# A change to a kernel

A Trainium2 kernel in raw Bass for eight cores. Each change is traced through the code before it is run; then its result is given, and at the end why.

## The inputs

From the reference program:

~~~python
D_MODEL = 1024
BATCH = 8
SEQ = 2048
DEPTH = 2
N_A_LAYERS = DEPTH // 2
N_B_LAYERS = DEPTH - N_A_LAYERS
EPS = 1e-5
SSM_EXPAND = 2
SSM_INNER = SSM_EXPAND * D_MODEL
SSM_HEAD_DIM = 64
SSM_HEADS = SSM_INNER // SSM_HEAD_DIM
SSM_GROUPS = 8
SSM_STATE = 128
SSM_CONV = 4
SSM_CHUNK = 256
SSM_CONV_DIM = SSM_INNER + 2 * SSM_GROUPS * SSM_STATE
SSM_PROJ = 2 * SSM_INNER + 2 * SSM_GROUPS * SSM_STATE + SSM_HEADS
ATT_HEAD_DIM = 64
ATT_Q_HEADS = D_MODEL // ATT_HEAD_DIM
ATT_KV_HEADS = 4
ATT_GROUP = ATT_Q_HEADS // ATT_KV_HEADS
WINDOW = 128
ROPE_THETA = 10000.0
FFN_DIM = 2816
FFN_CONV = 3
kernel_name = "yoco_mamba2_swa_sink_convffn"
def setup_inputs(seed: int = 0) -> dict:
    key = jax.random.key(seed)
    ks = jax.random.split(key, 32)
    qkv_dim = ATT_KV_HEADS * ATT_HEAD_DIM
    q_dim = ATT_Q_HEADS * ATT_HEAD_DIM
    x = jax.random.normal(ks[0], (BATCH, SEQ, D_MODEL), jnp.float32)
    positions = (jnp.arange(SEQ, dtype=jnp.int32)[None, :]
                 + jax.random.randint(ks[1], (BATCH, 1), 0, 4096, dtype=jnp.int32))
    dt0 = jnp.exp(jax.random.uniform(ks[6], (N_A_LAYERS, SSM_HEADS), jnp.float32,
                                     minval=math.log(1e-3), maxval=math.log(1e-1)))
    return {
        "x": x,
        "positions": positions,
        "a_norm": _gain(ks[2], (N_A_LAYERS, D_MODEL)),
        "a_in_proj": _dense(ks[3], (N_A_LAYERS, D_MODEL, SSM_PROJ), D_MODEL),
        "a_conv_w": jax.random.normal(ks[4], (N_A_LAYERS, SSM_CONV, SSM_CONV_DIM), jnp.float32) * (SSM_CONV ** -0.5),
        "a_conv_b": _small(ks[5], (N_A_LAYERS, SSM_CONV_DIM)),
        "a_dt_bias": dt0 + jnp.log(-jnp.expm1(-dt0)),
        "a_A_log": jnp.log(jax.random.uniform(ks[7], (N_A_LAYERS, SSM_HEADS), jnp.float32, minval=1.0, maxval=16.0)),
        "a_D": 1.0 + 0.1 * jax.random.normal(ks[8], (N_A_LAYERS, SSM_HEADS), jnp.float32),
        "a_gnorm": _gain(ks[9], (N_A_LAYERS, SSM_INNER)),
        "a_out_proj": _dense(ks[10], (N_A_LAYERS, SSM_INNER, D_MODEL), SSM_INNER),
        "kv_norm": _gain(ks[11], (D_MODEL,)),
        "w_kv": _dense(ks[12], (D_MODEL, 2 * qkv_dim), D_MODEL),
        "b_kv": _small(ks[13], (2 * qkv_dim,)),
        "k_norm": _gain(ks[14], (ATT_HEAD_DIM,)),
        "b_norm": _gain(ks[15], (N_B_LAYERS, D_MODEL)),
        "w_q": _dense(ks[16], (N_B_LAYERS, D_MODEL, q_dim), D_MODEL),
        "b_q": _small(ks[17], (N_B_LAYERS, q_dim)),
        "q_norm": _gain(ks[18], (N_B_LAYERS, ATT_HEAD_DIM)),
        "sinks": jax.random.normal(ks[19], (N_B_LAYERS, ATT_Q_HEADS), jnp.float32),
        "w_o": _dense(ks[20], (N_B_LAYERS, q_dim, D_MODEL), q_dim),
        "b_o": _small(ks[21], (N_B_LAYERS, D_MODEL)),
        "f_norm": _gain(ks[22], (DEPTH, D_MODEL)),
        "f_w_in": _dense(ks[23], (DEPTH, D_MODEL, 2 * FFN_DIM), D_MODEL),
        "f_conv_w": jax.random.normal(ks[24], (DEPTH, FFN_CONV, FFN_DIM), jnp.float32) * (FFN_CONV ** -0.5),
        "f_conv_b": _small(ks[25], (DEPTH, FFN_DIM)),
        "f_w_down": _dense(ks[26], (DEPTH, FFN_DIM, D_MODEL), FFN_DIM),
    }
~~~

## The kernel

This version passes the check below. Parts that the changes do not touch are left out, as marked.

~~~python
import math
from contextlib import ExitStack
import numpy as np
import ml_dtypes
import concourse.bass as bass
import concourse.mybir as mybir
from concourse.bass_utils import run_bass_kernel_spmd
F32 = mybir.dt.float32
BF16 = mybir.dt.bfloat16
I32 = mybir.dt.int32
AF = mybir.ActivationFunctionType
OP = mybir.AluOpType
DT_SIZE = {F32: 4, BF16: 2, I32: 4}
T = 2048
D = 1024
TB = 512
NBLK = T // TB
EPS = 1e-5
SSM_INNER = 2048
NHEAD = 32
FFN = 2816
NFC = FFN // 128
SAME_ENGINE_SYNC = True
SLOT = 16 * 128
M_TILES = [("dt",)] + [("in", g, k) for g in range(8) for k in range(3)] + [("outp", oc) for oc in range(8)]
F_GATE = {}
F_VAL = {}
_FIN = []
for _j in range(0, 4, 2):
    _FIN.append((("g", _j), ("g", _j + 1)))
for _j in range(NFC - 4):
    _FIN.append((("v", _j), ("g", _j + 4)))
for _j in range(NFC - 4, NFC, 2):
    _FIN.append((("v", _j), ("v", _j + 1)))
for _n, _pair in enumerate(_FIN):
    for _k, (_kind, _j) in enumerate(_pair):
        (F_GATE if _kind == "g" else F_VAL)[_j] = (("fin", _n), 8 * _k)
def _ffn_tiles(l):
    return [("fin", l, n) for n in range(NFC)] + [("fdn", l, n) for n in range(11)]
F_TILES = (_ffn_tiles(0) + [("wk",), ("wv",)] + [("wq", n) for n in range(4)] + [("wo", n) for n in range(4)] + _ffn_tiles(1))
NTILE = len(M_TILES) + len(F_TILES)
def _cst_layout():
    lay = {}
    off = 0
    def add(name, n):
        nonlocal off
        lay[name] = (off, n)
        off += n
    for nm in ["a_norm", "f_norm0", "f_norm1", "kv_norm", "b_norm"]:
# ... lines 50 to 71 left out
CST, NCST = _cst_layout()
CM = {"ident": (0, 128), "ones": (128, 128), "bd64": (256, 128), "perm": (384, 128),
      "mcur": (512, 128), "mprev": (640, 128), "m3": (768, 32), "um": (800, 512), "negp": (1312, 4096)}
NCM = 1312 + 4096
CF = {"identf": (0, 128), "sel127": (128, 128)}
NCF = 256
def _fm(v, nch):
    return np.ascontiguousarray(np.asarray(v, np.float32).reshape(nch, 128).T)
def _host_consts(inp):
    cst = np.zeros((128, NCST), np.float32)
    def put(name, arr):
        o, n = CST[name]
        cst[:, o:o + n] = np.asarray(arr, np.float32).reshape(128, n)
# ... lines 85 to 94 left out
    v[:96] = np.tile(inp["a_dt_bias"][0], 3)
    put("dtb3", v)
    v = np.zeros(128, np.float32)
    v[:96] = np.tile(inp["a_A_log"][0], 3)
# ... lines 99 to 116 left out
    half = 32
    inv_freq = (np.float32(10000.0) ** (-np.arange(half, dtype=np.float32) / np.float32(half))).astype(np.float32)
    put("invf", inv_freq[p % 32])
    put("sgn", np.where((p % 64) < 32, -1.0, 1.0))
# ... lines 121 to 127 left out
    put("bv", np.tile(inp["b_kv"][256:512][None, :], (128, 1)))
# ... lines 129 to 139 left out
    mprev = np.where(kk > qq, 0.0, -30000.0)
    cm[:, 512:640] = mcur
    cm[:, 640:768] = mprev
    o3 = CM["m3"][0]
    on = CM["negp"][0]
    ou = CM["um"][0]
    for h in range(32):
        for grp in range(3):
            cm[32 * grp + h, o3 + h] = 1.0
            cm[32 * grp + h, on + h * 128:on + (h + 1) * 128] = -1.0
    ue = (-54, -18, 18, 54)
    ve = (34, -2, -38, -74)
    for r in range(32):
        for q in range(4):
            cm[96 + r, ou + 4 * r + q:ou + 512:128] = 2.0 ** ue[q]
            cm[96 + r, on + 4 * r + q:on + 4096:128] = -(2.0 ** ve[q])
        for l in range(4 * r):
            cm[96 + r, on + l:on + 4096:128] = -(2.0 ** 70)
    cmb = cm.astype(ml_dtypes.bfloat16)
    cf = np.zeros((128, NCF), np.float32)
    cf[:, 0:128] = np.eye(128)
    cf[127, 128:256] = 1.0
    return cst, cmb, cf
class Op:
    __slots__ = ("eng", "fn", "deps", "signal", "count", "semkey", "inc", "idx", "grp")
class Builder:
    ENGS = ["pe", "act", "dve", "pool", "sp"]
    def __init__(self):
        self.nc = bass.Bass("TRN2", target_bir_lowering=False, dynamic_dma_scratch_size=4096)
        self.ops = {e: [] for e in self.ENGS}
        self.all_ops = []
        self.recs = {}
        self.dma_count = {}
        self.stack = ExitStack()
        self.rowbytes = {}
    def sb(self, name, shape, dt):
        name = "sb_" + name
        t = self.stack.enter_context(self.nc.sbuf_tensor(name, list(shape), dt))
        self.rowbytes[name] = int(np.prod(shape[1:])) * DT_SIZE[dt]
        return t
    def psum(self, name, shape, dt):
        name = "ps_" + name
        t = self.stack.enter_context(self.nc.psum_tensor(name, list(shape), dt))
        self.rowbytes[name] = int(np.prod(shape[1:])) * DT_SIZE[dt]
        return t
    def rect(self, ap):
        name = ap.tensor.name
        if name not in self.rowbytes:
            return None
        rb = self.rowbytes[name]
        esz = DT_SIZE[ap.dtype]
        offb = int(ap.offset) * esz
        p0 = offb // rb
        b0 = offb % rb
        dims = ap.ap
        npart = dims[0][1]
        ext = 0
        for st, n in dims[1:]:
            ext += (n - 1) * abs(st)
        b1 = b0 + (ext + 1) * esz
        ivs = None
        if name.startswith("ps_"):
            b0 = (b0 // 2048) * 2048
            b1 = ((b1 + 2047) // 2048) * 2048
        else:
            fd = [(abs(st), n) for st, n in dims[1:] if n > 1]
            if all(st > 0 for st, n in fd):
                if not fd:
                    ivs = ((b0, b0 + esz),)
                elif fd[-1][0] == 1:
                    cnt = 1
                    for st, n in fd[:-1]:
                        cnt *= n
                    if cnt <= 64:
                        starts = [0]
                        for st, n in fd[:-1]:
                            starts = [s0 + k * st for s0 in starts for k in range(n)]
                        run = fd[-1][1] * esz
                        raw = sorted((b0 + s0 * esz, b0 + s0 * esz + run) for s0 in starts)
                        merged = [list(raw[0])]
                        for lo_, hi_ in raw[1:]:
                            if lo_ <= merged[-1][1]:
                                merged[-1][1] = max(merged[-1][1], hi_)
                            else:
                                merged.append([lo_, hi_])
                        ivs = tuple((a, b_) for a, b_ in merged)
        return (name, p0, p0 + npart, b0, b1, ivs)
    @staticmethod
    def _ivs_overlap(a, b):
        i = j = 0
        while i < len(a) and j < len(b):
            if a[i][0] < b[j][1] and b[j][0] < a[i][1]:
                return True
            if a[i][1] <= b[j][1]:
                i += 1
            else:
                j += 1
        return False
    def _deps_for(self, op, reads, writes):
        deps = set()
        for is_w, aps in ((False, reads), (True, writes)):
            for ap in aps:
                r = self.rect(ap)
                if r is None:
                    continue
                name, p0, p1, b0, b1, ivs = r
                is_ps = name.startswith("ps_")
                lst = self.recs.setdefault(name, [])
                keep = []
                for rec in lst:
                    ov = not (rec[1] <= p0 or p1 <= rec[0] or rec[3] <= b0 or b1 <= rec[2])
                    if ov and ivs is not None and rec[6] is not None:
                        ov = self._ivs_overlap(ivs, rec[6])
                    if ov and (is_w or rec[4] or (is_ps and rec[5].eng != op.eng)) and rec[5] is not op:
                        deps.add(rec[5])
                    box_in = p0 <= rec[0] and rec[1] <= p1 and b0 <= rec[2] and rec[3] <= b1
                    if is_ps:
                        covered = is_w and box_in
                    else:
                        covered = is_w and box_in and ivs is not None and (len(ivs) == 1 or ivs == rec[6])
                    same_read = (not is_w) and (not rec[4]) and rec[5].eng == op.eng and rec[5].semkey == op.semkey \
                        and rec[0] == p0 and rec[1] == p1 and rec[2] == b0 and rec[3] == b1 and rec[6] == ivs
                    if not covered and not same_read:
                        keep.append(rec)
                keep.append([p0, p1, b0, b1, is_w, op, ivs])
                self.recs[name] = keep
        return deps
    def add(self, eng, fn, reads, writes, dma_sem=None):
        op = Op()
        op.eng = eng
        op.fn = fn
        op.signal = dma_sem is not None
        op.semkey = dma_sem if dma_sem is not None else eng
        op.inc = 16 if dma_sem is not None else 1
        op.count = None
        op.grp = None
        op.idx = len(self.all_ops)
        deps = self._deps_for(op, [a for a in reads if a is not None], [a for a in writes if a is not None])
        op.deps = []
        for d in deps:
            if d.semkey == eng and dma_sem is None and d.inc == 1:
                if eng == "pe" or not SAME_ENGINE_SYNC:
                    continue
            op.deps.append(d)
            d.signal = True
        self.ops[eng].append(op)
        self.all_ops.append(op)
        return op
    def mm(self, out, lhsT, rhs, start=True, stop=True):
        return self.add("pe", lambda e: e.matmul(out, lhsT, rhs, start=start, stop=stop),
                        [lhsT, rhs] + ([] if start else [out]), [out])
    def tr(self, out, in_, ident):
        return self.add("pe", lambda e: e.transpose(out, in_, ident), [in_, ident], [out])
    def act(self, out, in_, func, bias=None, scale=1.0):
        rd = [in_]
        kw = {}
        if bias is not None:
            kw["bias"] = bias
            if not isinstance(bias, (int, float)):
                rd.append(bias)
        if not isinstance(scale, (int, float)):
            rd.append(scale)
        kw["scale"] = scale
        return self.add("act", lambda e: e.activation(out, in_, func, **kw), rd, [out])
    def tt(self, out, in0, in1, op, eng="dve"):
        return self.add(eng, lambda e: e.tensor_tensor(out, in0, in1, op), [in0, in1], [out])
    def ts(self, out, in0, s1, s2, op0, op1=None, eng="dve"):
        rd = [in0] + [s for s in (s1, s2) if s is not None and not isinstance(s, (int, float))]
        if op1 is None:
            return self.add(eng, lambda e: e.tensor_scalar(out, in0, s1, None, op0), rd, [out])
        return self.add(eng, lambda e: e.tensor_scalar(out, in0, s1, s2, op0, op1), rd, [out])
    def stt(self, out, in0, scalar, in1, op0, op1):
        rd = [in0, in1] + ([] if isinstance(scalar, (int, float)) else [scalar])
        return self.add("dve", lambda e: e.scalar_tensor_tensor(out, in0, scalar, in1, op0, op1), rd, [out])
    def copy(self, out, in_, eng="dve"):
        return self.add(eng, lambda e: e.tensor_copy(out, in_), [in_], [out])
    def memset(self, ap, val, eng="dve"):
        return self.add(eng, lambda e: e.memset(ap, val), [], [ap])
    def dma(self, queue, out, in_, sem):
        return self.add(queue, lambda e: e.dma_start(out=out, in_=in_), [in_], [out], dma_sem=sem)
    def emit(self, final_waits):
        nc = self.nc
        cnt = {}
        for op in self.all_ops:
            if op.signal:
                cnt[op.semkey] = cnt.get(op.semkey, 0) + op.inc
                op.count = cnt[op.semkey]
        semkeys = sorted(cnt.keys())
        sems = {k: self.stack.enter_context(nc.semaphore("s_" + k)) for k in semkeys}
        self.nsems = len(sems)
        block = self.stack.enter_context(nc.Block())
        stats = {}
        def run(eng, e):
            waited = {}
            nw = 0
            for op in self.ops[eng]:
                need = {}
                for d in op.deps:
                    dc = (d.grp or d).count
                    if need.get(d.semkey, 0) < dc:
                        need[d.semkey] = dc
                for k, v in need.items():
                    if waited.get(k, 0) < v:
                        e.wait_ge(sems[k], v)
                        waited[k] = v
                        nw += 1
                ins = op.fn(e)
                if op.signal:
                    ins.then_inc(sems[op.semkey], op.inc)
            if eng == "sp":
                for k in final_waits:
                    if k in cnt:
                        e.wait_ge(sems[k], cnt[k])
            stats[eng] = (len(self.ops[eng]), nw)
        @block.tensor
        def _(e):
            run("pe", e)
        @block.scalar
        def _(e):
            run("act", e)
        @block.vector
        def _(e):
            run("dve", e)
        @block.gpsimd
        def _(e):
            run("pool", e)
        @block.sync
        def _(e):
            run("sp", e)
        self.stats = stats
class Flow:
    def __init__(self):
        self.q = []
        self.now = 0
    def later(self, n, fn):
        h = [self.now + n, fn, False]
        self.q.append(h)
        return h
    def _go(self, h):
        h[2] = True
        h[1]()
    def tick(self):
        self.now += 1
        while True:
            due = [h for h in self.q if not h[2] and h[0] <= self.now]
            if not due:
                break
            self._go(due[0])
        self.q = [h for h in self.q if not h[2]]
    def ensure(self, h):
        while h is not None and not h[2]:
            for x in self.q:
                if not x[2]:
                    self._go(x)
                    break
        self.q = [x for x in self.q if not x[2]]
    def drain(self):
        while self.q:
            self.ensure(self.q[-1])
    def run(self, steps):
        for _, f in steps:
            f()
            self.tick()
        self.drain()
class Ring:
    def __init__(self, K, name, nslot, w32, w16, written):
        self.K = K
        self.name = name
        self.nslot = nslot
        self.w32, self.w16, self.written = w32, w16, written
        self.buf = K.sb("ring_" + name, [128, nslot, SLOT], BF16)
        self.plan = []
        self.pos = {}
        self.issued = 0
        self.freed = set()
        self.low = 0
    def add(self, key, tile, first):
        self.pos[key] = len(self.plan)
        self.plan.append((key, tile, first))
    def upto(self, i):
        while self.issued <= min(i, len(self.plan) - 1):
            j = self.issued
            _, tile, first = self.plan[j]
            slot = j % self.nslot
            if first:
                self.K.dma("pool", self.buf[:, slot, :], self.w32[tile], f"{self.name}c{slot}")
            else:
                o = self.K.dma("sp", self.buf[:, slot, :], self.w16[tile], f"{self.name}{slot}")
                o.deps.append(self.written[tile])
            self.issued += 1
    def get(self, key):
        self.upto(self.low + self.nslot - 1)
        j = self.pos[key]
        _, tile, first = self.plan[j]
        slot = j % self.nslot
        assert j < self.issued and j >= self.low
        if first and tile not in self.written:
            self.written[tile] = self.K.dma("sp", self.w16[tile], self.buf[:, slot, :], f"{self.name}w{slot}")
            self.written[tile].signal = True
        return self.buf[:, slot, :]
    def free(self, key):
        self.freed.add(self.pos[key])
        while self.low in self.freed:
            self.low += 1
        self.upto(self.low + self.nslot - 1)
class Banks:
    def __init__(self, ids):
        self.ids = ids
        self.n = 0
    def __call__(self):
        self.n += 1
        return self.ids[(self.n - 1) % len(self.ids)]
def weave(*lists):
    tot = [sum(c for c, _ in l) or 1.0 for l in lists]
    idx = [0] * len(lists)
    done = [0.0] * len(lists)
    out = []
    while True:
        best = None
        for i, l in enumerate(lists):
            if idx[i] < len(l):
                key = (done[i] + 0.5 * l[idx[i]][0]) / tot[i]
                if best is None or key < best[0]:
                    best = (key, i)
        if best is None:
            return out
        i = best[1]
        out.append(lists[i][idx[i]])
        done[i] += lists[i][idx[i]][0]
        idx[i] += 1
def build(dumps=()):
    K = Builder()
    nc = K.nc
    FL = Flow()
    later = FL.later
    def din(name, shape, dt=F32):
        return nc.dram_tensor(name, list(shape), dt, kind="ExternalInput").ap()
    x_d = din("x", [T, D])
    pos_d = din("pos", [1, T], I32)
    cst_d = din("cst", [128, NCST])
    cm_d = din("cm", [128, NCM], BF16)
    cf_d = din("cf", [128, NCF])
    w32_d = din("w32", [NTILE, 128, SLOT])
    out_d = nc.dram_tensor("out", [T, D], F32, kind="ExternalOutput").ap()
    w16_d = nc.dram_tensor("w16", [NTILE, 128, SLOT], BF16, kind="Internal").ap()
    er_d = [nc.dram_tensor(f"er_scr{i}", [32, TB], BF16, kind="Internal").ap() for i in range(2)]
    cst = K.sb("cst", [128, NCST], F32)
    cm = K.sb("cm", [128, NCM], BF16)
    cf = K.sb("cf", [128, NCF], F32)
    xT2 = K.sb("xT", [128, 2, 8, TB], F32)
    kT = K.sb("kT", [128, 2, 2 * TB], BF16)
    vtok = K.sb("vtok", [128, 8, 256], BF16)
    prevF = K.sb("prevF", [128, 2048], F32)
    prevB = K.sb("prevB", [128, 2048], BF16)
    halo_m = K.sb("halo_m", [128, 32, 3], F32)
    fix_m = K.sb("fix_m", [128, 32, 3], F32)
    halo_f = K.sb("halo_f", [128, 2, NFC, 2], F32)
    fix_f = K.sb("fix_f", [128, 2, NFC, 2], F32)
    fixt = K.sb("fixt", [128, 32], F32)
    written = {}
    mring = Ring(K, "mw", 4, w32_d, w16_d, written)
    fring = Ring(K, "fw", 4, w32_d, w16_d, written)
    ybuf = K.sb("ybuf", [128, 16, TB], BF16)
    hM = K.sb("hM", [128, 8, TB], BF16)
    xcb = K.sb("xcb", [128, 2, 2, TB], BF16)
    BCb = K.sb("BCb", [128, 2, 2, TB], BF16)
    macc = K.sb("macc", [128, 4, TB], F32)
    Btok = K.sb("Btok", [128, 4, 128], BF16)
    xtok = K.sb("xtok", [128, 4, 256], BF16)
    xE = K.sb("xE", [128, 4, 256], BF16)
    CBb = K.sb("CBb", [128, 512], BF16)
    Er = K.sb("Er", [128, 4, TB], BF16)
    Eb = K.sb("Eb", [128, 2, 512], BF16)
    Wt = K.sb("Wt", [128, 2, 512], BF16)
# ... lines 514 to 545 left out
    def xin(tl):
        return xin_a[:, tl, :] if tl < 2 else xin_b[:, tl - 2, :]
    def C(name, j=None, n=None):
        o, w = CST[name]
        if j is None:
            return cst[:, o:o + w]
        return cst[:, o + j:o + j + (n or 1)]
    def CMv(name):
        o, w = CM[name]
        return cm[:, o:o + w]
    ident = CMv("ident")
    ones = CMv("ones")
    identf = cf[:, 0:128]
    sel127 = cf[:, 128:256]
    for b in range(NBLK):
        for t, key in enumerate(M_TILES):
            mring.add((b,) + key, t, b == 0)
        for t, key in enumerate(F_TILES):
            fring.add((b,) + key, len(M_TILES) + t, b == 0)
    def t16(v):
        return v.rearrange("p (a n) -> p a n", n=128)
# ... lines 567 to 576 left out
    K.copy(AHs[96:128, :], CMv("um")[96:128, :])
    K.act(avec[0:96, :], C("alog3")[0:96, :], AF.Exp)
    K.ts(avec[0:96, :], avec[0:96, :], -1.0, None, OP.mult)
    K.act(esink[:], C("sink"), AF.Exp)
    silu_q = []
    def flush_silu():
        for f in silu_q:
            f()
        silu_q.clear()
    def rstd(dst, bank, n):
        K.act(dst, ps[:, bank, :], AF.Ln, bias=epsb[:, 0:1], scale=1.0 / n)
        K.act(dst, dst, AF.Exp, scale=-0.5)
    class Stats:
        def __init__(self, bank, sq, n, cnt=8):
            self.bank, self.sq, self.n, self.cnt, self.i = bank, sq, n, cnt, 0
        def square(self, src):
            i = self.i
            self.i += 1
            v = self.sq[:, i % 2, :]
            K.act(v, src, AF.Square)
            def mm():
                K.mm(ps[:, self.bank, :], ones, v, start=(i == 0), stop=(i == self.cnt - 1))
            return later(2, mm)
    def conv(acc, pb, taps, bias, fix, halo):
        n = len(taps) - 1
        K.act(acc, pb, AF.Identity, bias=bias, scale=taps[n])
        K.act(halo, pb[:, TB - n:TB], AF.Copy)
        K.tt(acc[:, 0:n], acc[:, 0:n], fix, OP.add)
        for k in range(n - 1, -1, -1):
            s = n - k
            K.stt(acc[:, s:TB], pb[:, 0:TB - s], taps[k], acc[:, s:TB], OP.mult, OP.add)
    def split3(AH, src, tmp):
        K.copy(AH[0:96, :], src[0:96, :])
        K.tt(tmp[0:96, :], src[0:96, :], AH[0:96, :], OP.subtract)
        K.copy(AH[32:64, :], tmp[32:64, :])
        K.copy(AH[64:96, :], tmp[64:96, :])
        K.tt(tmp[64:96, :], tmp[64:96, :], AH[64:96, :], OP.subtract)
        K.copy(AH[64:96, :], tmp[64:96, :])
    er_write = {}
    er_fetch = {}
    def mixer_steps(b):
# ... lines 618 to 623 left out
        S = []
        st = Stats(yb, msq, D)
        hs = {}
        for tl in range(4):
            for c2 in range(2):
                def ld(tl=tl, c2=c2):
                    bk = b_in()
                    for q in range(4):
                        K.tr(ps[:, bk, q * 128:(q + 1) * 128], xin(tl)[:, (4 * c2 + q) * 128:(4 * c2 + q + 1) * 128], identf)
                    later(1, lambda: K.act(xT[:, 4 * c2:4 * c2 + 4, tl * 128:(tl + 1) * 128],
                                           ps[:, bk, :].rearrange("p (c n) -> p c n", c=4), AF.Copy))
                S.append((1000.0, ld))
        for c in range(0, 8, 2):
            def sqs(c=c):
                FL.drain() if solo else None
                for c_ in (c, c + 1):
                    hs["st"] = st.square(xT[:, c_, :])
            S.append((900.0, sqs))
        def napply():
            FL.ensure(hs["st"])
            rstd(mln[:], yb, D)
            for c in range(8):
                K.stt(hM[:, c, :], xT[:, c, :], C("a_norm", c), mln[:], OP.mult, OP.mult)
        S.append((600.0, lambda: None))
        S.append((600.0, napply))
        def dt1():
            w = mring.get((b, "dt"))[:, 0:768].rearrange("p (a n) -> p a n", n=96)
            bk = b_x()
            for kc in range(8):
                K.mm(ps[0:96, bk, :], w[:, kc, :], hM[:, kc, :], start=(kc == 0), stop=(kc == 7))
            mring.free((b, "dt"))
            def fbuf(x):
                return x[:].rearrange("p a n -> p (a n)").bitcast(F32)[0:96, :]
            e, d3, a3, tm = fbuf(Eb), fbuf(Wt), fbuf(Cs), fbuf(xE)[:, 0:TB]
            K.act(e, ps[0:96, bk, :], AF.Exp, bias=C("dtb3")[0:96, :])
            K.act(d3, e, AF.Ln, bias=1.0)
            K.ts(a3, d3, avec[0:96, :], None, OP.mult)
            for t in range(4):
                sl = slice(t * 128, (t + 1) * 128)
                K.add("dve", (lambda en, sl=sl: en.tensor_tensor_scan(e[:, sl], onesf[0:96, :], a3[:, sl], 0.0, OP.mult, OP.add)),
                      [onesf[0:96, :], a3[:, sl]], [e[:, sl]])
            K.act(eAb[:], e[0:32, :], AF.Exp)
            er_write[b] = K.dma("sp", er_d[b % 2], eAb[:], f"erw{b % 2}")
            fetch(0)
            for t in range(4):
                sl = slice(t * 128, (t + 1) * 128)
                K.act(Ssb[0:32, sl], e[0:32, sl], AF.Exp, bias=e[0:32, t * 128 + 127:t * 128 + 128], scale=-1.0)
            K.tt(Ssb[0:32, :], Ssb[0:32, :], d3[0:32, :], OP.mult)
            K.copy(Ssb[32:64, :], e[32:64, :])
            K.ts(a3, d3, 2.0 ** -60, None, OP.max)
            K.act(a3, a3, AF.Ln)
            K.tt(a3, e, a3, OP.subtract)
            split3(AHl, e, tm)
            split3(AHs, a3, tm)
        S.append((1800.0, dt1))
        def fetch(g):
            o = K.dma("sp", Er[:], er_d[b % 2][4 * g:4 * g + 4, :].unsqueeze(0).to_broadcast([128, 4, TB]), "er")
            o.deps.append(er_write[b])
        def dt2():
            bk = b_x()
            for t in range(4):
                K.tr(ps[:, bk, t * 64:(t + 1) * 64], Ssb[:, t * 128:(t + 1) * 128], identf[0:64, 0:64])
            K.copy(tokS[:].rearrange("p a n -> p (a n)"), ps[:, bk, 0:256])
            bk = b_x()
            K.mm(ps[:, bk, 0:128].rearrange("p (a n) -> p a n", a=4), sel127, tokS[:, :, 32:64])
            K.act(cdec[:].rearrange("p a n -> p (a n)"), ps[:, bk, 0:128], AF.Exp)
        ready = {}
        def inproj(g):
            out = []
            for i in range(6):
                def f(i=i):
                    key = (b, "in", g, i // 2)
                    w = t16(mring.get(key))
                    bk = b_in()
                    for kc in range(8):
# ... lines 699 to 701 left out
                    if i >= 4:
                        silu_q.append(lambda: K.act(ybuf[:, 2 * g + i - 4, :], ps[:, bk, :], AF.Silu))
                        if i == 5:
                            ready[g] = later(1, flush_silu)
                        return
                    j = 2 * g + i if i < 2 else (16 + g if i == 2 else 24 + g)
                    acc = macc[:, i, :]
                    def post():
                        conv(acc, ps[:, bk, :], [C(f"cw{k}", j) for k in range(4)], C("cb", j), fix_m[:, j, :], halo_m[:, j, :])
                        dst = xcb[:, g % 2, i, :] if i < 2 else BCb[:, g % 2, i - 2, :]
                        silu_q.append(lambda: K.act(dst, acc, AF.Silu))
                    later(1, post)
                out.append((1726.0, f))
# ... lines 715 to 720 left out
            def cb():
                FL.ensure(ready[g])
                bk = b_x()
                for t in range(4):
                    K.mm(ps[:, bk, t * 128:(t + 1) * 128], Bg[:, t * 128:(t + 1) * 128], Cg[:, t * 128:(t + 1) * 128])
                h["cb"] = later(1, lambda: K.act(CBb[:], ps[:, bk, :], AF.Copy))
            def xtr():
                bk = b_x()
                pb = ps[:, bk, :].bitcast(BF16)
                for t in range(4):
                    for c in range(2):
                        K.tr(pb[:, t * 256 + c * 128:t * 256 + (c + 1) * 128], xc[:, c, t * 128:(t + 1) * 128], ident)
                def post():
                    K.act(xtok[:].rearrange("p a n -> p (a n)"), pb, AF.Copy)
                    K.tt(xE[:].rearrange("p a (h d) -> p a h d", d=64), xtok[:].rearrange("p a (h d) -> p a h d", d=64),
                         tokS[:, :, 4 * g:4 * g + 4].unsqueeze(3).to_broadcast([128, 4, 4, 64]), OP.mult)
                h["x"] = later(1, post)
            def btr():
                bk = b_x()
                pb = ps[:, bk, :].bitcast(BF16)
                for t in range(4):
                    K.tr(pb[:, t * 128:(t + 1) * 128], Bg[:, t * 128:(t + 1) * 128], ident)
                h["b"] = later(1, lambda: K.act(Btok[:].rearrange("p a n -> p (a n)"), pb[:, 0:512], AF.Copy))
# ... lines 744 to 752 left out
                def v4(x):
                    return x.rearrange("p (h n) -> p h n", h=4)
                def post():
                    FL.ensure(h["cb"])
                    K.act(Eb[:, t % 2, :], ps[:, bk, :], AF.Exp)
                    K.tt(v4(Cs[:, t % 2, :]), Er[:, :, sl], Cg[:, sl].unsqueeze(1).to_broadcast([128, 4, 128]), OP.mult)
                    K.tt(v4(Wt[:, t % 2, :]), v4(Eb[:, t % 2, :]), CBb[:, sl].unsqueeze(1).to_broadcast([128, 4, 128]), OP.mult)
                    if t == 3 and g < 7:
                        fetch(g + 1)
# ... lines 762 to 784 left out
                def post():
                    K.tt(prevF[:, gs], stmp[:], ps[:, bk, 0:256], OP.add)
                    K.act(prevB[:, gs], prevF[:, gs], AF.Copy)
# ... lines 788 to 790 left out
                    def ypost():
                        for j in range(2):
                            K.stt(ytmp[:, j, :], xc[:, j, ts_], C("Dc", 2 * g + j), ps[:, yb, j * 256:(j + 1) * 256], OP.mult, OP.add)
                        K.tt(ybuf[:, 2 * g:2 * g + 2, ts_], ytmp[:], ybuf[:, 2 * g:2 * g + 2, ts_], OP.mult)
# ... lines 795 to 804 left out
            def a():
                FL.ensure(gy[g]["y"])
                for c in range(2):
                    K.act(msq[:, c, :], ybuf[:, 2 * g + c, :], AF.Square)
            def m():
                bk = b_x()
                for c in range(2):
                    K.mm(ps[:, bk, :], ones, msq[:, c, :], start=(c == 0), stop=(c == 1))
                def post():
                    rstd(mln[:], bk, 256)
                    for c in (2 * g, 2 * g + 1):
                        K.stt(ybuf[:, c, :], ybuf[:, c, :], C("gn", c), mln[:], OP.mult, OP.mult)
                gy[g]["n"] = later(1, post)
# ... lines 818 to 833 left out
            def m(o, k, hi):
                K.tt(o, C(f"cw{k}"), hl[:, :, hi], OP.mult, eng="pool")
# ... lines 836 to 862 left out
                    def post():
                        K.tt(xT[:, oc, :], xT[:, oc, :], ps[:, bk, :], OP.add)
                        hs["st2"] = st2.square(xT[:, oc, :])
                    hs["op"] = later(1, post)
                S.append((1726.0, f))
        def end():
            FL.ensure(hs["op"])
            FL.ensure(hs["st2"])
            rstd(fln[:], yb, D)
        S.append((200.0, end))
        return S
    def rest_steps(b):
# ... lines 875 to 878 left out
        S = []
        hs = {}
        def norm_apply(outs):
            for lo in range(0, len(outs), 4):
                def f(lo=lo):
                    for dst, c, gain in outs[lo:lo + 4]:
                        K.stt(dst, xT[:, c, :], gain, fln[:], OP.mult, OP.mult)
                S.append((1500.0, f))
        def stats_end(name):
            def f():
                FL.ensure(hs[name + "p"])
                FL.ensure(hs[name])
                rstd(fln[:], ids[-1], D)
            S.append((1000.0, f))
# ... lines 893 to 907 left out
                    def post():
                        conv(acc, ps[:, bk, :], [C(f"fcw{l}_{k}", j) for k in range(3)], C(f"fcb{l}", j),
                             fix_f[:, l, j, :], halo_f[:, l, j, :])
                        silu_q.append(lambda: K.act(uF[:, j, :], acc, AF.Silu))
                        if j % 4 == 3 or j == NFC - 1:
                            hv[j // 4] = later(0, flush_silu)
# ... lines 914 to 925 left out
                    def post():
                        jl = min(j // 4 * 4 + 3, NFC - 1)
                        FL.ensure(hv["g", jl])
                        FL.ensure(hv[j // 4])
                        K.tt(uF[:, j, :], uF[:, j, :], ps[:, bk, :], OP.mult)
# ... lines 931 to 938 left out
            def hfix():
                FL.ensure(hv["u"])
                hl, fx = halo_f[:, l], fix_f[:, l]
                t = fixt[:, 0:NFC]
                K.tt(fx[:, :, 0], C(f"fcw{l}_0"), hl[:, :, 0], OP.mult, eng="pool")
                K.tt(t, C(f"fcw{l}_1"), hl[:, :, 1], OP.mult, eng="pool")
                K.tt(fx[:, :, 0], fx[:, :, 0], t, OP.add, eng="pool")
                K.tt(fx[:, :, 1], C(f"fcw{l}_0"), hl[:, :, 1], OP.mult, eng="pool")
                if l == 0:
                    rope_tables(b)
# ... lines 949 to 967 left out
                        def post():
                            K.tt(xT[:, oc, :], xT[:, oc, :], ps[:, bk, :], OP.add)
                            if not last:
                                hs["fs"] = st.square(xT[:, oc, :])
# ... lines 972 to 975 left out
        def rope_tables(b):
# ... lines 977 to 981 left out
            TWO_PI = 2.0 * math.pi
# ... lines 983 to 999 left out
        def attn():
# ... lines 1001 to 1004 left out
            L = [facc[:, 0, :], facc[:, 1, :]]
            Q = [facc[:, 2, :], facc[:, 3, :], uTail[:, 0, :]]
# ... lines 1007 to 1024 left out
                    def post():
                        if n >= 3:
                            FL.ensure(hq["c", n - 3])
                        K.act(Q[r], ps[:, bk, :], AF.Identity, bias=bias)
                        K.act(fsq[:, n % 2, :], Q[r], AF.Square)
                    hq["a", n] = later(1, post)
                return (1726.0, f)
            def stat(n):
                def f():
                    FL.ensure(hq["a", n])
                    bk = bk_()
                    K.mm(ps[:, bk, :], CMv("bd64"), fsq[:, n % 2, :])
                    def post():
                        rstd(L[n % 2], bk, 64)
                        K.stt(qn[:, n % 2, :], Q[n % 3], C("kn") if n < 2 else C("qn"), L[n % 2], OP.mult, OP.mult)
                    hq["b", n] = later(1, post)
                return (400.0, f)
            def rot(n):
                def f():
                    FL.ensure(hq["b", n])
                    bk = bk_()
                    K.mm(ps[:, bk, :], CMv("perm"), qn[:, n % 2, :])
                    def post():
                        dst = kT[:, n, ko:ko + TB] if n < 2 else qT_v[:, (n - 2) // 4, (n - 2) % 4, :]
                        q, t = Q[n % 3], Tt[n % 2]
                        K.tt(t, qn[:, n % 2, :], cosT[:], OP.mult)
                        K.tt(q, ps[:, bk, :], sinT[:], OP.mult)
                        K.tt(dst, t, q, OP.add)
                    hq["c", n] = later(1, post)
                return (400.0, f)
            def vproj(tl):
                def f():
                    w = fring.get((b, "wv")).rearrange("p (a n) -> p a n", n=256)
                    bk = bk_()
                    for kc in range(8):
                        K.mm(ps[:, bk, 0:256], hkvT[:, kc, tl * 128:(tl + 1) * 128], w[:, kc, :], start=(kc == 0), stop=(kc == 7))
                    if tl == 3:
                        fring.free((b, "wv"))
                    later(1, lambda: K.tt(vtok[:, (b % 2) * 4 + tl, :], ps[:, bk, 0:256], C("bv"), OP.add))
                return (900.0, f)
# ... lines 1065 to 1098 left out
                def f():
                    if u == 0:
                        FL.drain()
                    P0 = half * 64
                    bk = b_s()
                    sc = ps[:, bk, :].rearrange("p (i q) -> p i q", i=4)
                    K.mm(sc, kT[P0:P0 + 64, pi, (kt % 8) * 128:(kt % 8 + 1) * 128], qT_v[P0:P0 + 64, pi, :, nl * 128:(nl + 1) * 128],
                         start=True, stop=False)
                    K.mm(sc, ident, CMv("mprev" if prev else "mcur").unsqueeze(1).to_broadcast([128, 4, 128]), start=False, stop=True)
                    info[u] = later(1, lambda: K.act(PTb[:, u % 4, :], ps[:, bk, :], AF.Exp, scale=0.125))
# ... lines 1109 to 1126 left out
                        def norm():
                            v = dtot.rearrange("p (i q) -> p i q", i=4)
                            K.tt(v, ps[:, bd_, :].rearrange("p (i q) -> p i q", i=4),
                                 esink[:, pi * 4:pi * 4 + 4].unsqueeze(2).to_broadcast([128, 4, 128]), OP.add)
                            K.act(dtot, dtot, AF.Ln)
                            K.act(dtot, dtot, AF.Exp, scale=-1.0)
                            K.tt(attT_v[:, pi, :, nl * 128:(nl + 1) * 128], ps[:, bo_, :].rearrange("p (i q) -> p i q", i=4), v, OP.mult)
                        cur["n"] = later(1, norm)
                return (430.0, f)
            LAG = 2
# ... lines 1137 to 1154 left out
                    def post():
                        K.stt(xT[:, oc, :], ps[:, bk, :], C("bo", oc), xT[:, oc, :], OP.add, OP.add)
                        hs["as"] = st.square(xT[:, oc, :])
# ... lines 1158 to 1164 left out
                    def f(tl=tl, c2=c2):
                        if tl == 0 and c2 == 0:
                            FL.ensure(hs["fsp"])
                        bk = bo()
                        for q in range(4):
                            K.tr(ps[:, bk, q * 128:(q + 1) * 128], xT[:, 4 * c2 + q, tl * 128:(tl + 1) * 128], identf)
                        def post():
                            K.act(xo_v[:, tl, c2 * 512:(c2 + 1) * 512], ps[:, bk, :], AF.Copy)
                            if c2 == 1:
                                K.dma("sp", out_d[t0 + tl * 128:t0 + (tl + 1) * 128, :], xo_v[:, tl, :], f"out{tl}")
                        later(1, post)
# ... lines 1176 to 1189 left out
_CACHE = {}
def _lay_weights(inp):
    w = np.zeros((NTILE, 128, SLOT), np.float32)
    def cols(m, c0, n):
        k = m.shape[0] // 128
        return m[:, c0:c0 + n].reshape(k, 128, n).transpose(1, 0, 2)
# ... lines 1196 to 1200 left out
    for t, key in enumerate(M_TILES + F_TILES):
# ... lines 1202 to 1237 left out
def _prep_inputs(inputs):
    inp = {k: np.asarray(v) for k, v in inputs.items()}
    cst, cmb, cf = _host_consts(inp)
    shared = {"cst": cst, "cm": cmb, "cf": cf, "w32": _lay_weights(inp)}
    maps = []
    for c in range(8):
        m = dict(shared)
        m["x"] = np.ascontiguousarray(inp["x"][c])
        m["pos"] = np.ascontiguousarray(inp["positions"][c].reshape(1, T).astype(np.int32))
        maps.append(m)
    return maps
def kernel(**inputs):
    maps = _prep_inputs(inputs)
    K, _ = build()
    res = run_bass_kernel_spmd(K.nc, maps, core_ids=list(range(8)))
    return np.stack([np.asarray(r["out"], dtype=np.float32) for r in res.results], axis=0)
~~~

## The check

Each version is built for the chip and then run in the instruction-level simulator with its race detector on. The run must end, and the outputs must be finite and agree with the reference within bounds. A version can fail by a data race, a semaphore race, a deadlock, NaN or inf, wrong values, a read of memory that it has not written, or a refusal by the build. The simulator fills memory that was never written with NaN and refuses most reads of bytes that still belong to an earlier tile.

## Change 1, to the kernel above

~~~diff
--- before.py
+++ after.py
@@ -1,3 +1,4 @@
+import heapq
 import math
 from contextlib import ExitStack
 import numpy as np
@@ -22,6 +23,7 @@
 NFC = FFN // 128
 SAME_ENGINE_SYNC = True
 SLOT = 16 * 128
+SWITCH = 300
 M_TILES = [("dt",)] + [("in", g, k) for g in range(8) for k in range(3)] + [("outp", oc) for oc in range(8)]
 F_GATE = {}
 F_VAL = {}
@@ -161,7 +163,15 @@
     cf[127, 128:256] = 1.0
     return cst, cmb, cf
 class Op:
-    __slots__ = ("eng", "fn", "deps", "signal", "count", "semkey", "inc", "idx", "grp")
+    __slots__ = ("eng", "fn", "deps", "order", "signal", "count", "semkey", "inc", "idx", "cost", "lat", "tab", "prio")
+def _n(ap):
+    k = 1
+    for _, c in ap.ap[1:]:
+        k *= c
+    return k
+def _f32(*aps):
+    return any(a is not None and not isinstance(a, (int, float)) and DT_SIZE[a.dtype] == 4 for a in aps)
+TABLE = {AF.Silu: 1, AF.Sin: 1, AF.Exp: 2, AF.Ln: 2}
 class Builder:
     ENGS = ["pe", "act", "dve", "pool", "sp"]
     def __init__(self):
@@ -264,19 +274,21 @@
                 keep.append([p0, p1, b0, b1, is_w, op, ivs])
                 self.recs[name] = keep
         return deps
-    def add(self, eng, fn, reads, writes, dma_sem=None):
+    def add(self, eng, fn, reads, writes, dma_sem=None, cost=200.0, lat=0.0, tab=0):
         op = Op()
+        op.cost, op.lat, op.tab = cost, lat, tab
+        op.prio = None
         op.eng = eng
         op.fn = fn
         op.signal = dma_sem is not None
         op.semkey = dma_sem if dma_sem is not None else eng
         op.inc = 16 if dma_sem is not None else 1
         op.count = None
-        op.grp = None
         op.idx = len(self.all_ops)
         deps = self._deps_for(op, [a for a in reads if a is not None], [a for a in writes if a is not None])
+        op.order = sorted(deps, key=lambda d: d.idx)
         op.deps = []
-        for d in deps:
+        for d in op.order:
             if d.semkey == eng and dma_sem is None and d.inc == 1:
                 if eng == "pe" or not SAME_ENGINE_SYNC:
                     continue
@@ -287,9 +299,10 @@
         return op
     def mm(self, out, lhsT, rhs, start=True, stop=True):
         return self.add("pe", lambda e: e.matmul(out, lhsT, rhs, start=start, stop=stop),
-                        [lhsT, rhs] + ([] if start else [out]), [out])
+                        [lhsT, rhs] + ([] if start else [out]), [out], cost=max(70.0, 0.418 * _n(out)))
     def tr(self, out, in_, ident):
-        return self.add("pe", lambda e: e.transpose(out, in_, ident), [in_, ident], [out])
+        return self.add("pe", lambda e: e.transpose(out, in_, ident), [in_, ident], [out],
+                        cost=250.0 if _f32(in_) else 80.0)
     def act(self, out, in_, func, bias=None, scale=1.0):
         rd = [in_]
         kw = {}
@@ -300,30 +313,105 @@
         if not isinstance(scale, (int, float)):
             rd.append(scale)
         kw["scale"] = scale
-        return self.add("act", lambda e: e.activation(out, in_, func, **kw), rd, [out])
+        c = (200.0 if isinstance(scale, (int, float)) else 360.0) + 0.8 * _n(out)
+        return self.add("act", lambda e: e.activation(out, in_, func, **kw), rd, [out], cost=c, tab=TABLE.get(func, 0))
     def tt(self, out, in0, in1, op, eng="dve"):
-        return self.add(eng, lambda e: e.tensor_tensor(out, in0, in1, op), [in0, in1], [out])
+        n = _n(out)
+        c = (150.0 + 1.06 * n if _f32(out, in0, in1) else 80.0 + 0.65 * n) if eng == "dve" else 200.0 + 1.8 * n
+        return self.add(eng, lambda e: e.tensor_tensor(out, in0, in1, op), [in0, in1], [out], cost=c)
     def ts(self, out, in0, s1, s2, op0, op1=None, eng="dve"):
         rd = [in0] + [s for s in (s1, s2) if s is not None and not isinstance(s, (int, float))]
+        c = 150.0 + 0.6 * _n(out)
         if op1 is None:
-            return self.add(eng, lambda e: e.tensor_scalar(out, in0, s1, None, op0), rd, [out])
-        return self.add(eng, lambda e: e.tensor_scalar(out, in0, s1, s2, op0, op1), rd, [out])
+            return self.add(eng, lambda e: e.tensor_scalar(out, in0, s1, None, op0), rd, [out], cost=c)
+        return self.add(eng, lambda e: e.tensor_scalar(out, in0, s1, s2, op0, op1), rd, [out], cost=c)
     def stt(self, out, in0, scalar, in1, op0, op1):
         rd = [in0, in1] + ([] if isinstance(scalar, (int, float)) else [scalar])
-        return self.add("dve", lambda e: e.scalar_tensor_tensor(out, in0, scalar, in1, op0, op1), rd, [out])
+        return self.add("dve", lambda e: e.scalar_tensor_tensor(out, in0, scalar, in1, op0, op1), rd, [out],
+                        cost=190.0 + 1.1 * _n(out))
     def copy(self, out, in_, eng="dve"):
-        return self.add(eng, lambda e: e.tensor_copy(out, in_), [in_], [out])
+        return self.add(eng, lambda e: e.tensor_copy(out, in_), [in_], [out], cost=150.0 + 0.55 * _n(out))
     def memset(self, ap, val, eng="dve"):
         return self.add(eng, lambda e: e.memset(ap, val), [], [ap])
     def dma(self, queue, out, in_, sem):
-        return self.add(queue, lambda e: e.dma_start(out=out, in_=in_), [in_], [out], dma_sem=sem)
+        n = _n(out) * DT_SIZE[out.dtype] * out.ap[0][1]
+        n = max(n, _n(in_) * DT_SIZE[in_.dtype] * in_.ap[0][1])
+        return self.add(queue, lambda e: e.dma_start(out=out, in_=in_), [in_], [out], dma_sem=sem,
+                        cost=900.0 if queue == "pool" else 60.0, lat=n / 190.0)
+    def schedule(self):
+        n = len(self.all_ops)
+        left = [len(op.order) for op in self.all_ops]
+        succ = [[] for _ in range(n)]
+        for op in self.all_ops:
+            for d in op.order:
+                succ[d.idx].append(op)
+        rdy = [0.0] * n
+        t = {e: 0.0 for e in self.ENGS}
+        future = {e: [] for e in self.ENGS}
+        ready = {e: [] for e in self.ENGS}
+        out = {e: [] for e in self.ENGS}
+        dma_free = 0.0
+        table = 0
+        def key(op):
+            return op.prio if op.prio is not None else op.idx
+        for op in self.all_ops:
+            if left[op.idx] == 0:
+                heapq.heappush(future[op.eng], (0.0, op.idx))
+        done = 0
+        while done < n:
+            best = None
+            for e in self.ENGS:
+                if ready[e]:
+                    s = t[e]
+                elif future[e]:
+                    s = max(t[e], future[e][0][0])
+                else:
+                    continue
+                if best is None or s < best[0]:
+                    best = (s, e)
+            s, e = best
+            while future[e] and future[e][0][0] <= s:
+                i = heapq.heappop(future[e])[1]
+                ready[e].append((key(self.all_ops[i]), i))
+            if e == "act":
+                pick = min(ready[e], key=lambda x: x[0] + (SWITCH if self.all_ops[x[1]].tab not in (0, table) else 0))
+            else:
+                pick = min(ready[e])
+            ready[e].remove(pick)
+            op = self.all_ops[pick[1]]
+            fin = s + op.cost
+            if op.tab and op.tab != table:
+                fin += 1283.0
+                table = op.tab
+            t[e] = fin
+            if op.semkey != e:
+                dma_free = max(dma_free, fin + 1500.0) + op.lat
+                fin = dma_free
+            out[e].append(op)
+            done += 1
+            for d in succ[op.idx]:
+                i = d.idx
+                r = fin + (60.0 if d.eng == e else 120.0)
+                if e == "pe" and d.eng == "pe":
+                    r = fin
+                if r > rdy[i]:
+                    rdy[i] = r
+                left[i] -= 1
+                if left[i] == 0:
+                    heapq.heappush(future[d.eng], (rdy[i], i))
+        self.ops = out
+        self.est = max(t.values())
     def emit(self, final_waits):
         nc = self.nc
+        for op in self.all_ops:
+            op.order = sorted(set(op.order) | set(op.deps), key=lambda d: d.idx)
+        self.schedule()
         cnt = {}
-        for op in self.all_ops:
-            if op.signal:
-                cnt[op.semkey] = cnt.get(op.semkey, 0) + op.inc
-                op.count = cnt[op.semkey]
+        for e in self.ENGS:
+            for op in self.ops[e]:
+                if op.signal:
+                    cnt[op.semkey] = cnt.get(op.semkey, 0) + op.inc
+                    op.count = cnt[op.semkey]
         semkeys = sorted(cnt.keys())
         sems = {k: self.stack.enter_context(nc.semaphore("s_" + k)) for k in semkeys}
         self.nsems = len(sems)
@@ -335,7 +423,7 @@
             for op in self.ops[eng]:
                 need = {}
                 for d in op.deps:
-                    dc = (d.grp or d).count
+                    dc = d.count
                     if need.get(d.semkey, 0) < dc:
                         need[d.semkey] = dc
                 for k, v in need.items():
~~~

### Trace

1. The diff in order.
   - `import heapq` and `SWITCH = 300` feed the scheduler.
   - `Op` loses `grp` and gains `order`, `cost`, `lat`, `tab`, `prio`. `_n`, `_f32` and `TABLE` are cost helpers.
   - `add` stores every dependency in `op.order`, PE-on-PE ones included. `op.deps` is filtered as before.
   - `mm`, `tr`, `act`, `tt`, `ts`, `stt`, `copy` and `dma` pass costs, and the emitted instruction is the same.
   - `schedule` replaces each engine's list with a list-scheduled order.
   - `emit` merges late `deps` into `order`, schedules, then counts semaphores in the new engine order.
   - `run` uses `d.count` instead of `(d.grp or d).count`.
   - `_deps_for` is not altered. No buffer, bank or shape changes.

2. Helpers. `_n(ap)` multiplies `ap.ap[1:]`, the field `rect` already uses. `DT_SIZE[a.dtype]` covers F32, BF16 and I32. Operands reach the instructions unchanged, so no legality question arises. No printed line sets `grp` to anything but `None`, so dropping it alters no printed wait.

3. Deadlock? Every member of `order` has a smaller `idx`: it comes either from a record or from `o.deps.append(self.written[tile])` and `o.deps.append(er_write[b])`, both created earlier. The graph is acyclic. `left[i]` is `len(op.order)` after the union, and each predecessor decrements it once. The lists come from one global topological sequence, so a wait on `d.count` needs only ops placed before the waiter. No cycle.

4. Semaphore counts. With new order A, C, B on one engine, the counts are 1, 2, 3 in that order, because the loop walks `self.ops[e]`. Waits read those counts. The printed DMA keys are each used by one queue: `mwc0` on pool, `mw0` and `mww0` on sp. Two loads into slot 0 (j=0 and j=4) are separated by the write record on `buf[:, 0, :]` and its readers. Two `erw0` writes are separated by the read of `eAb`. Two `er` fetches are separated by the records on `Er`. Closed for the printed keys.

5. DRAM is untracked, since `rect` returns None. Can the `er_d[0]` write of block 2 pass block 0's fetch? Block 2's `a3` overwrites the `Cs` buffer, which needs block 1's users of `Cs`. Those read `Er` after block 1's fetch, which overwrote `Er` after block 0's. The chain holds. `w16` reads carry `written[tile]`.

6. PE order without semaphores. PE-on-PE dependencies are still skipped in `deps` but kept in `order`. `rect` rounds PSUM to 2048 bytes, so overlapping matmuls in one bank keep program order, as does each `start=False` chain. The Trainium skill's PSUM page says a first matmul clears bits over the bank and written quadrants. Groups in a bank are not interleaved any differently from before, so accumulation survives.

7. Read records are next. `_deps_for` computes `same_read`: a new read by the same engine, same semkey and same box removes the older read record (`if not covered and not same_read: keep.append(rec)`). A later writer therefore depends on the newest read only. Before the change that sufficed: the engine list was program order, so waiting for the newer count covered the older read. Is there now an edge from the older read to the newer? `if ov and (is_w or rec[4] or (is_ps and rec[5].eng != op.eng))` is false for two SBUF reads by one engine. So `order` holds no such edge, and none from the older read to the writer.

8. Does the priority restore it? `pick = min(ready[e])` prefers low idx only among ready ops. If the older read waits for its output and the newer does not, the newer goes first. A writer may then be satisfied by the newer count while the older read is still to come.

9. Test places that close.
   - `conv`: the Identity and halo reads of a bank share a rounded box. The last DVE `stt` needs `acc`, written by the Identity, so the next bank writer still follows both.
   - `ypost`: j=0 and j=1 read one rounded bank. Both become ready together as far as printed, and idx keeps j=0 first.
   - `napply`: eight reads of `mln` collapse to c=7. The next writer of `mln` lies downstream of matmuls consuming all eight chunks of `hM`.
   - `fln` in `norm_apply`: in the first FFN, projections consuming every chunk precede the next stats.
   - `inproj` weights: by `i // 2`, two projections share a tile. Their slice lines are left out and decide nothing here.

10. A place that does not close: `vproj`. Trips tl=0,1,2,3 all read `w[:, kc, :]` of one `wv` slot with equal boxes, so after tl=3 only tl=3's eight reads remain. The output bank is `bk_()`, rotated among `proj`, `stat`, `rot` and `vproj`. Earlier users of those banks are freed by different engines: ACT for Q and `rstd`, DVE for `sinT` and `bv`. Suppose tl=2's bank awaits a DVE reader and tl=3's was released by ACT. Then tl=3's matmuls are ready first. `fring.free` lets the load four tiles ahead target this slot, with dependencies on tl=3's reads and other records, but not on tl=2's. `vproj` tl=2 would read a slot being overwritten. The weaving order is left out, so this is possible rather than shown on a given trip.

11. A tighter place is `PTb[:, u % 4, :]`, written by an ACT Exp. The lines of the consuming matmuls are left out. `norm` shows two result banks, `bd_` and `bo_`. It reads `bd_` first, runs Ln and Exp on ACT, then reads `bo_`, so the denominator bank is released roughly two ACT ops earlier. If the value matmul precedes the denominator matmul in program order and both read the whole `PTb` slot, the second may be hoisted while the first waits. The Exp at u+4 would wait only for the hoisted read. This reinforces step 10 but rests partly on unseen lines.

12. Consequence type. An unordered PE read against a DMA or ACT write of the same SBUF bytes is found by the race detector before wrong values are compared. NaN is not expected, since the bytes hold finite data.

13. Weighing. Counts, acyclicity, PSUM chains and DRAM edges hold. The fault is that the record pruning assumed FIFO program order that `schedule` removes. ACT picks with a 300-index allowance, which disturbs bank release times, and thousands of PE ops are reordered over four blocks. Index priority and dataflow hide many cases, so a lucky schedule may pass. The forecast is a data race on a buffer read repeatedly by one engine, with a pass still possible.

Verdict before the run: it fails with a data race (chance of passing: 36 in 100).

### Result

The version failed with a data race.

~~~text
RaceCondition: Single-core race (core 0)
WRITE(sb_facc) without proper synchronization with prior op READ(sb_facc) which is PE instruction #2995, but this WRITE is only synchronized with PE instructions through #2988.
Prior Instruction I-3708 :  PE Matmult out=[dt.float32@ps_ps_set+265216:[[4096, 64], [1, 512]]] in=[dt.bfloat16@sb_facc_set:[[4096, 128], [1, 512]], dt.bfloat16@sb_vtok_set+64:[[2048, 128], [1, 64]]] start_tensor_calc=True stop_tensor_calc=False tile_size=(128, 64) tile_position=(0, 64)  update:S[s_pe]++1
Current Instruction I-13964 : ACT Activation out=[dt.bfloat16@sb_facc_set:[[4096, 128], [1, 512]]] in=[dt.float32@ps_ps_set+2048:[[4096, 128], [1, 512]], 0, 0.125, 0] func=ActivationFunctionType.Exp  update:S[s_act]++1
~~~

## Trying a fix

Steps 7, 8 and 11 found it: PE #2995, start_tensor_calc=True, reads vtok and sb_facc's first 512 BF16 columns; ACT Exp I-13964, scale 0.125, rewrites them after waiting only through #2988. Its likely reader, the denominator matmul, was hoisted. Keeping every read record also mends step 10's vproj.

~~~diff
--- before.py
+++ after.py
@@ -268,7 +268,5 @@
                     else:
                         covered = is_w and box_in and ivs is not None and (len(ivs) == 1 or ivs == rec[6])
-                    same_read = (not is_w) and (not rec[4]) and rec[5].eng == op.eng and rec[5].semkey == op.semkey \
-                        and rec[0] == p0 and rec[1] == p1 and rec[2] == b0 and rec[3] == b1 and rec[6] == ivs
-                    if not covered and not same_read:
+                    if not covered:
                         keep.append(rec)
                 keep.append([p0, p1, b0, b1, is_w, op, ivs])
~~~

Every overlapping read now stays recorded until a write covers it, and that write takes both its order edge and its wait from all of them, so the largest scheduled count covers each read. All edges still point to smaller indices, so no cycle appears. Record lists and semaphore counts grow somewhat. The remaining risk is a DRAM or shared-key dependence in left-out lines that leaned on queue order, hidden because the run stopped early; a pass is likely. Chance of passing: 82 in 100.

The patched version passed the check.

The run confirms that with every read record kept, no race is reported and the outputs agree; the patched version was not run on a chip. The patch cures the fault: a covering write waits for all overlapping reads, while `schedule` stays free to reorder the reads. It gives up shorter record lists. That the denominator matmul was hoisted stays a guess at left-out lines, and step 10's `vproj` case was not tested alone.

## Why change 1 failed

A wait on a newer count covers an older read only while the newer instruction stays behind it in its engine's list. Before the change `self.ops[eng]` was filled in program order, which protected these reads; two SBUF reads have no edge in `order`. The rule comes from the code.

A chip could be harmed too: the Trainium skill's overview says engines are ordered only by semaphores and that unsynced access to the same memory is a real hazard.

The trace in hindsight. The forecast was right. Step 7 decided it, naming the pruned read and the missing edge; step 11 reached the buffer itself, `PTb`.

Step 6 has a false claim: "Groups in a bank are not interleaved any differently from before". `rect` keeps partition ranges, so outputs on disjoint partitions of one bank get no edge between them and may be reordered. Its conclusion stands for different quadrants, whose accumulation groups are independent by the Trainium skill's PSUM page.

Step 11 supposed that the value matmul comes before the denominator matmul; the message agrees without proving it. Step 10's `vproj` case rests on left-out weaving and no run showed it; by the code, the patched version closes it through the same deletion.

To carry over. When a change lets instructions of one engine leave program order, check every dependency record that was pruned because a later instruction on that engine stood in for an earlier one.
